# A change to a kernel

A Trainium2 kernel in Tile for eight cores. Each change is traced through the code before it is run; then its result is given, and at the end why.

## The inputs

From the reference program:

~~~python
D_MODEL = 1024
BATCH = 1
SEQ = 1024
DEPTH = 1
N_META = 16
D_MIX = D_MODEL
EPS = 1e-6
DIFF_HEADS = 4
DIFF_QK_DIM = 64
DIFF_V_DIM = 2 * DIFF_QK_DIM
DIFF_WIDTH = DIFF_HEADS * DIFF_V_DIM
ATTN_BLOCK = 128
REL_BUCKETS = 32
REL_MAX_DIST = 128
HGRN_HEADS = 4
HGRN_EXPAND = 128
HGRN_WIDTH = D_MIX - DIFF_WIDTH
HGRN_HEAD_V = HGRN_WIDTH // HGRN_HEADS
HGRN_KDIM = HGRN_HEADS * HGRN_EXPAND
HGRN_CHUNK = 16
COL_SIZES = [DIFF_HEADS * 2 * DIFF_QK_DIM,
             DIFF_HEADS * 2 * DIFF_QK_DIM,
             DIFF_WIDTH,
             HGRN_KDIM,
             HGRN_KDIM,
             HGRN_WIDTH,
             HGRN_WIDTH]
IN_COLS = sum(COL_SIZES)
SPLITS = [int(s) for s in np.cumsum(COL_SIZES)[:-1]]
D_FF = 2816
CONV_WIDTH = 3
kernel_name = "hymba_diffattn_hgrn2_convffn_layer"
_drawn_inputs = setup_float32
def setup_float32(seed: int = 0) -> dict:
    key = jax.random.key(0)
    ks = jax.random.split(key, 17)
    f32 = jnp.float32
    def nrm(k, shape, s):
        return jax.random.normal(k, shape, f32) * s
    def gain(k, shape):
        return 1.0 + 0.02 * jax.random.normal(k, shape, f32)
    return {
        "x": nrm(ks[0], (BATCH, SEQ, D_MODEL), 1.0),
        "meta_tokens": nrm(ks[1], (N_META, D_MODEL), 1.0),
        "rel_bias_table": nrm(ks[2], (REL_BUCKETS, DIFF_HEADS), 0.5),
        "hgrn_lb_logits": nrm(ks[3], (DEPTH + 1, HGRN_KDIM), 0.1),
        "ln_mix_pre": gain(ks[4], (DEPTH, D_MODEL)),
        "ln_mix_post": gain(ks[5], (DEPTH, D_MODEL)),
        "w_in": nrm(ks[6], (DEPTH, D_MODEL, IN_COLS), D_MODEL ** -0.5),
        "diff_lambda": nrm(ks[7], (DEPTH, 4, DIFF_QK_DIM), 0.1),
        "diff_subln": gain(ks[8], (DEPTH, DIFF_V_DIM)),
        "hgrn_gnorm": gain(ks[9], (DEPTH, HGRN_HEAD_V)),
        "w_out": nrm(ks[10], (DEPTH, D_MIX, D_MODEL), D_MIX ** -0.5),
        "ln_ffn_pre": gain(ks[11], (DEPTH, D_MODEL)),
        "ln_ffn_post": gain(ks[12], (DEPTH, D_MODEL)),
        "w_ffn_up": nrm(ks[13], (DEPTH, D_MODEL, 2 * D_FF), D_MODEL ** -0.5),
        "ffn_conv_w": nrm(ks[14], (DEPTH, CONV_WIDTH, 2 * D_FF), CONV_WIDTH ** -0.5),
        "ffn_conv_b": nrm(ks[15], (DEPTH, 2 * D_FF), 0.01),
        "w_ffn_down": nrm(ks[16], (DEPTH, D_FF, D_MODEL), D_FF ** -0.5),
    }
def setup_float32(seed=0):
    import zlib
    import numpy as np
    out = dict(_drawn_inputs(seed))
    spreads = {}
    factors = {'ln_mix_post': 3.299,
     'diff_subln': 4.154,
     'hgrn_gnorm': 5.17,
     'ln_ffn_pre': 3.39,
     'ln_ffn_post': 4.999,
     'ffn_conv_b': 6.939}
    for name, (base, spread) in spreads.items():
        noise = np.random.default_rng([zlib.crc32(name.encode()), seed]).standard_normal(out[name].shape)
        drawn = base * np.exp(spread * noise) if base else spread * noise
        out[name] = __import__('jax').numpy.asarray(drawn.astype(out[name].dtype))
    for name, factor in factors.items():
        out[name] = (out[name] * factor).astype(out[name].dtype)
    return out
def setup_inputs():
    return {k: jnp.asarray(v).astype(jnp.bfloat16) for k, v in setup_float32(0).items()}
~~~

## The kernel

This version passes the check below. Parts that the changes do not touch are left out, as marked.

~~~python
import math
import ml_dtypes
import numpy as np
import concourse.bass as bass
import concourse.tile as tile
from concourse import mybir
from concourse.replica_groups import get_cc_xor_peer_info
BF = mybir.dt.bfloat16
F32 = mybir.dt.float32
I16 = mybir.dt.int16
A = mybir.AluOpType
AF = mybir.ActivationFunctionType
AX = mybir.AxisListType
D = 1024
KT = 8
NM = 16
SEQ = 1024
L = NM + SEQ
FF = 2816
FS = FF // 8
EPS = 1e-6
LAM_INIT = 0.2
CL = 40.0
GROUPS = [list(range(8))]
ORDER = """
pk:0 z1 pq ek:0 ro z2 pk:1 z3 zq z4 pi z0 mg rc ei k1 k2 ek:1 em pu pv:0 chain:0 chain:1 chain:2 chain:3 ev:0
chain:4 chain:5 chain:6 chain:7 k3 pv:1 vl chain:8 chain:9 chain:10 chain:11 pg ev:1 chain:12 chain:13 chain:14 chain:15 se
eg mm rm:4 po rm:5 o1 rm:6 sg rm:7 mr:1 rm:0 ms:1 pvs:1 sp:1:0 sp:1:1 o2 rm:1 pvm:1:0 sp:1:2 pvm:1:1 rm:2 sp:1:3 o3 pvm:1:2 rm:3
sp:1:4 pvm:1:3 mr:0 mh sp:1:5 pvm:1:4 sp:1:6 pvm:1:5 sp:1:7 pvm:1:6 mq ms:0 pvs:0 pvm:1:7 on:1:0 sp:0:0 on:1:1 sp:0:1 pvm:0:0 ot:1
sp:0:2 pvm:0:1 sp:0:3 pvm:0:2 on:0:0 vtt pvm:0:3 hb on:0:1 ht ot:0 sa xoc wh:0 wh:1 wh:2 wh:3 wm:6
"""
def input_shard_spec():
    return {}
def _consts():
    ident = np.eye(128, dtype=np.float32).astype(ml_dtypes.bfloat16)
    anti = np.eye(128, dtype=np.float32)[::-1].copy().astype(ml_dtypes.bfloat16)
    d = np.arange(384) - 127
    n = np.maximum(d, 0)
    nf = np.maximum(n, 1).astype(np.float32)
    large = 16 + (np.log(nf / np.float32(16)) / np.float32(math.log(8)) * np.float32(16)).astype(np.int32)
    bucket = np.where(n < 16, n, np.minimum(large, 31))
    oneh = np.zeros((33, 384), np.float32)
    for x in range(384):
        if d[x] < 0:
            oneh[32, x] = -1e30
        else:
            oneh[bucket[x], x] += 1.0
            oneh[31, x] -= 1.0
    oneh = oneh.astype(ml_dtypes.bfloat16)
    s = np.arange(128)[:, None] % 32
    t = np.arange(32)[None, :]
    leaf = np.tile((s <= t).astype(np.int16), (1, 4))
    core = np.zeros((8, 128, 4), np.float32)
    for c in range(8):
        core[c, :, 0] = float(c % 2 == 0)
        core[c, :, 1] = float(c % 2 == 1)
        core[c, :, 2] = float(c < 4)
        core[c, :, 3] = float(c >= 4)
    return ident, anti, oneh, leaf, core
def kernel(tc, ins, outs):
    nc = tc.nc
    V, S, P, T = nc.vector, nc.scalar, nc.gpsimd, nc.tensor
    ident_np, anti_np, oneh_np, leaf_np, core_np = _consts()
    c_ident = nc.inline_tensor(ident_np, name="c_ident")
    c_anti = nc.inline_tensor(anti_np, name="c_anti")
    c_oneh = nc.inline_tensor(oneh_np, name="c_oneh")
    c_leaf = nc.inline_tensor(leaf_np, name="c_leaf")
    c_core = nc.inline_tensor(core_np, name="c_core")
    pid = nc.partition_id()
    head = pid // 2
    par = pid % 2
    own = par * 512 + NM
    oth = par * -512 + (NM + 512)
    x2 = ins["x"][0]
    w_in = ins["w_in"][0].rearrange("(k p) c -> p k c", p=128)
    wo_src = ins["w_out"][0].rearrange("(k p) c -> p k c", p=128)
    wu_src = ins["w_ffn_up"][0].rearrange("(k p) c -> p k c", p=128)
    wd_src = ins["w_ffn_down"][0].rearrange("(r f) c -> f r c", f=FS)
    out2 = outs[0][0]
    with (
        tc.sbuf_pool(name="sb", bufs=1) as sb,
        tc.psum_pool(name="psa", bufs=4) as psa,
        tc.psum_pool(name="psh", bufs=3) as psh_,
        tc.psum_pool(name="psm", bufs=1) as psm_,
        tc.tile_pool(name="dr", bufs=1, space=bass.MemoryType.DRAM) as dr,
        tc.manual_schedule(),
    ):
        def ab(name):
            return psa.tile([128, 512], F32, name=name, tag="a")
        def abh(name):
            return psa.tile([128, 1024], BF, name=name, tag="a")
        def bank(name):
            return psh_.tile([128, 512], F32, name=name, tag="h")
        def bankh(name):
            return psh_.tile([128, 1024], BF, name=name, tag="h")
        def mbank(name):
            return psm_.tile([128, 512], F32, name=name, tag="m")
        def st(shape, dt, name):
            return pool[-1].tile(shape, dt, name=name)
# ... lines 100 to 104 left out
        rG = [st([128 if j < 2 else 96, 8, 128], BF, f"rG{j}") for j in range(3)]
        rO = [st([128, 8, 512], BF, f"rO{j}") for j in range(2)]
        shared = [rS[:], rH[:], rA[:], *[r[:] for r in rX], *[r[:] for r in rG], *[r[:] for r in rO]]
        ident = st([128, 128], BF, "ident")
        anti = st([128, 128], BF, "anti")
        oneh = st([33, 384], BF, "oneh")
        leaf = st([128, 128], I16, "leaf")
        core = st([128, 4], F32, "core")
        vec1 = st([8, 128], BF, "vec1")
        vec2 = st([4, 128], BF, "vec2")
        vec = st([40, 128], BF, "vec")
        tabx = st([33, 1], BF, "tabx")
        lamv = st([128, 4, 64], BF, "lamv")
        gpost = st([128, D], BF, "gpost")
        wo = st([128, KT, D], BF, "wo")
        wu = st([128, KT, 2 * FS], BF, "wu")
        xo = st([128, KT, 130], BF, "xo")
        phase_a = tc.sbuf_pool(name="pa", bufs=1)
# ... lines 123 to 130 left out
        xm = st([16, D], BF, "xm")
        S.dma_start(out=vec1[:], in_=ins["ln_mix_pre"][0].rearrange("(k p) -> k p", p=128))
        S.dma_start(out=ident[:], in_=c_ident[:, :])
        S.dma_start(out=xm[:], in_=ins["meta_tokens"][:, :])
        S.preload_act_table_set("natural_log_exp_and_others")
        SY = nc.sync
        def ldx(k):
            SY.dma_start(out=xT[:, k, NM:L], in_=x2[:, k * 128:(k + 1) * 128], transpose=True)
        for k in range(KT):
            ldx(k)
        SY.dma_start(out=wqk[:, :, 0:64], in_=w_in[:, :, bass.ds(pid * 64, 64)])
        SY.dma_start(out=wqk[:, :, 64:128], in_=w_in[:, :, bass.ds(512 + pid * 64, 64)])
        SY.dma_start(out=wq[:], in_=w_in[:, :, bass.ds(1536 + head * 128, 128)])
        SY.dma_start(out=wi[:], in_=w_in[:, :, bass.ds(2560 + head * 128, 128)])
        SY.dma_start(out=wv[:], in_=w_in[:, :, bass.ds(1024 + head * 128, 128)])
        SY.dma_start(out=wg[:], in_=w_in[:, :, bass.ds(3072 + head * 128, 128)])
        def ldp(out, src):
            P.dma_start(out=out, in_=src)
        TH = NM + 512
        onesr = st([128, TH], BF, "onesr")
        ones = sb.tile([128, 128], BF, name="ones")
        V.memset(ones[:], 1.0)
        V.memset(onesr[:], 1.0)
        V.memset(tabx[:], 1.0)
        V.memset(vec[:], 0.0)
        ldp(wf[:], w_in[:, :, bass.ds(2048 + head * 128, 128)])
        ldp(oneh[:], c_oneh[:, :])
        ldp(tabx[0:32, :], ins["rel_bias_table"][:, bass.ds(head, 1)])
        ldp(vec2[0:2, :], ins["hgrn_lb_logits"][:, bass.ds(head * 128, 128)])
        ldp(vec2[2:3, :], ins["hgrn_gnorm"][:, :])
        ldp(vec2[3:4, :], ins["diff_subln"][:, :])
        ldp(core[:], c_core[bass.ds(pid, 1), :, :].rearrange("a p c -> (a p) c"))
        ldp(lamv[:].rearrange("p a b -> p (a b)"), ins["diff_lambda"][0].rearrange("a b -> (a b)").partition_broadcast(128))
        onef = st([1, 1], BF, "onef")
        V.memset(onef[:], 1.0)
        epsc = sb.tile([128, 1], F32, name="epsc")
# ... lines 167 to 189 left out
        with tc.collective(replica_groups=GROUPS, shared_outs=shared, sems=12) as cc:
            sems = list(cc.sems)
            def send_ag(dst, src, pat="R p f -> S p R f"):
                s = sems.pop()
                cc.remote_dma_broadcast_einops(dst, src, remote_sem=s, repeat=pat)
                cc.wait_inc(s, 16, acquire=[dst])
            def send_aa(dst, src):
                s = sems.pop()
                cc.remote_dma_broadcast_einops(dst, src, remote_sem=s, rearrange="R p S f -> S p R f")
                cc.wait_inc(s, 16, acquire=[dst])
            vt1 = sb.tile([128, 8], F32, name="vt1")
            pv = bankh("pv")
            T.transpose(pv[:, 0:8], vec1[:, :], ident[0:8, 0:8])
            V.tensor_copy(vt1[:], pv[:, 0:8])
            for k in range(KT):
                T.transpose(pv[:, 16 + k * 16:16 + (k + 1) * 16], xm[:, k * 128:(k + 1) * 128], ident[0:16, 0:16])
            V.tensor_copy(xT[:, :, 0:NM], pv[:, 16:144].rearrange("p (k t) -> p k t", t=16))
            vt2 = sb.tile([128, 4], F32, name="vt2")
            lbt = st([128, 4], F32, "lbt")
            lb = lbt[:, 2:3]
            def lower_bound():
                pv2 = bankh("pv2")
                T.transpose(pv2[:, 0:4], vec2[:, :], ident[0:4, 0:4])
                V.tensor_copy(vt2[:], pv2[:, 0:4])
                V.tensor_tensor(lbt[:, 0:1], vt2[:, 1:2], vt2[:, 0:1], A.subtract)
                V.tensor_scalar(lbt[:, 0:1], lbt[:, 0:1], CL, -CL, A.min, A.max)
                S.activation(lbt[:, 1:2], lbt[:, 0:1], AF.Exp)
                V.tensor_scalar(lbt[:, 1:2], lbt[:, 1:2], 1.0, None, A.add)
                V.reciprocal(lbt[:, 2:3], lbt[:, 1:2])
            fm = st([128, 1], F32, "fm")
            lt = st([128, 2, 64], F32, "lt")
            ls = st([128, 6], F32, "ls")
            def lam():
                lv = lamv[:].rearrange("p (a b) c -> p a b c", b=2)
                V.tensor_tensor(lt[:], lv[:, :, 0, :], lv[:, :, 1, :], A.mult)
                V.tensor_reduce(ls[:, 0:2], lt[:], axis=AX.X, op=A.add)
                S.activation(ls[:, 2:4], ls[:, 0:2], AF.Exp)
                V.tensor_tensor(ls[:, 4:5], ls[:, 3:4], ls[:, 2:3], A.subtract)
                V.tensor_scalar(ls[:, 4:5], ls[:, 4:5], -LAM_INIT, None, A.add)
                V.scalar_tensor_tensor(fm[:], ls[:, 4:5], core[:, 1:2], core[:, 0:1], A.mult, A.add)
            xg = st([128, KT, L], BF, "xg")
            psq = [ab("psq0"), ab("psq1")]
            pf = bank("pf")
            mb = mbank("mb")
            for k in range(KT):
                sq = pool[-1].tile([128, L], BF, name="sq", tag="sq", bufs=3)
                if k % 2 == 0 or k == 7:
                    S.activation(sq[:], xT[:, k, :], AF.Square)
                    V.tensor_scalar(xg[:, k, :], xT[:, k, :], vt1[:, k:k + 1], None, A.mult)
                else:
                    V.tensor_scalar(xg[:, k, :], xT[:, k, :], vt1[:, k:k + 1], None, A.mult)
                    V.tensor_tensor(sq[:], xT[:, k, :], xT[:, k, :], A.mult)
                if k == 0:
                    for i in range(3):
                        T.matmul(warm[:], ones[:], onesr[:, 0:512], start=True, stop=True)
                if k == 1:
                    pbk = ab("pbk")
                    T.matmul(pbk[0:1, 0:384], tabx[:], oneh[:], start=True, stop=True)
                    vrow = st([1, 384], BF, "vrow")
                    V.tensor_copy(vrow[:], pbk[0:1, 0:384])
                    vdr = dr.tile([1, 384], BF, name="vdr")
                    P.dma_start(out=vdr[:], in_=vrow[:])
                    va_ = vdr[:]
                if k == 3:
                    lower_bound()
                if k == 6:
                    lam()
                e = dict(start=k == 0, stop=k == KT - 1)
                T.matmul(pf[:], wf[:, k, :], xg[:, k, bass.ds(own, 512)], **e)
                T.matmul(mb[:, 16:32], wf[:, k, :], xg[:, k, 0:NM], skip_group_check=True, **e)
                T.matmul(psq[0][:], ones[:], sq[:, bass.ds(own, 512)], **e)
                T.matmul(mb[:, 0:16], ones[:], sq[:, 0:NM], start=False, stop=k == KT - 1, skip_group_check=True)
                T.matmul(psq[1][:], ones[:], sq[:, bass.ds(oth, 512)], **e)
            hk = st([128, 256], BF, "hk")
            SY.dma_start(out=hk[:], in_=bass.AP(tensor=va_.tensor, offset=va_.offset, ap=[[1, 128], [1, 256]]))
            ldp(anti[:], c_anti[:, :])
            ldp(leaf[:], c_leaf[:, :])
            P.memset(Ab[:], 0.0)
            P.memset(stH[:], 0.0)
            P.memset(stA[:], 0.0)
            for k in range(0, KT, 2):
                k_ = (k + 4) % 8
                SY.dma_start(out=wo[:, k_:k_ + 2, :], in_=wo_src[:, k_:k_ + 2, :])
            for h_ in range(2):
                SY.dma_start(out=wu[:, :, h_ * FS:(h_ + 1) * FS], in_=wu_src[:, :, bass.ds(h_ * FF + pid * FS, FS)])
            rown = st([128, TH], F32, "rown")
            roth = st([128, 512], F32, "roth")
            S.activation(rown[:, NM:TH], psq[0][:], AF.Ln, bias=epsc[:], scale=1.0 / D)
            S.activation(rown[:, 0:NM], mb[:, 0:16], AF.Ln, bias=epsc[:], scale=1.0 / D)
            S.activation(rown[:], rown[:], AF.Exp, scale=-0.5)
            rb = st([1, L], BF, "rb")
            zf = st([128, TH], F32, "zf")
            ef = st([128, TH], F32, "ef")
            l1 = st([128, TH], F32, "l1")
            lf, kk, G = zf, ef, l1
            Gc = G[:, NM:TH].rearrange("p (c t) -> p c t", t=32)
            Dl = st([128, TH], F32, "Dl")
            EQ = st([128, TH], BF, "EQ")
            EK = st([128, TH], BF, "EK")
            E0 = st([128, 512], F32, "E0")
            dec = st([128, 17], F32, "dec")
            qh = st([128, TH], F32, "qh")
            kl = st([128, TH], BF, "kl")
            ql = st([128, TH], BF, "ql")
            q0 = st([128, 512], BF, "q0")
            vm = st([16, 128], BF, "vm")
            vh = st([128, 4, 128], BF, "vh")
            zg = st([128, TH], F32, "zg")
            zc = st([128, TH], F32, "zc")
            klT = st([128, 4, 128], BF, "klT")
            klm = st([16, 128], BF, "klm")
            Sc = st([128, 16, 128], BF, "Sc")
            Se = st([128, 128], BF, "Se")
            S0 = st([128, 128], BF, "S0")
            osq = st([128, TH], BF, "osq")
            rh = st([128, TH], F32, "rh")
            mxh = st([2, 1], F32, "mxh")
            negm = st([128, 8], BF, "negm")
            negh = st([2, 1], BF, "negh")
            ptm = st([16, 2 + SEQ], BF, "ptm")
            oT = st([128, 8, 128], BF, "oT")
            ohh = st([2, 128], BF, "ohh")
            li = st([128, 9], F32, "li")
            vt = sb.tile([128, 40], F32, name="vt")
            vtb = sb.tile([128, 8], BF, name="vtb")
            sub8 = sb.tile([128, 1], F32, name="sub8")
            X = {}
            pt = {}
            def tp():
                return pool[-1].tile([128, 128], F32, name="Tp", tag="Tp", bufs=12)
            def proj_own(dst, w):
                for k in range(KT):
                    T.matmul(dst[:], w[:, k, :], xg[:, k, bass.ds(own, 512)], start=k == 0, stop=k == KT - 1)
            def meta(w, m0):
                for k in range(KT):
                    T.matmul(mb[:, m0:m0 + 16], w[:, k, :], xg[:, k, 0:NM], start=k == 0, stop=k == KT - 1,
                             skip_group_check=True)
            def mg():
                meta(wqk, 64)
                meta(wg, 48)
                for w, c0 in ((wi, 96), (wv, 224)):
                    for k in range(KT):
                        T.matmul(mb[0:16, c0:c0 + 128], xg[:, k, 0:NM], w[:, k, :], start=k == 0, stop=k == KT - 1,
                                 skip_group_check=True)
                rs()
            def z1():
                V.tensor_tensor(zf[:, NM:TH], pf[:], rown[:, NM:TH], A.mult)
                V.tensor_tensor(zf[:, 0:NM], mb[:, 16:32], rown[:, 0:NM], A.mult)
                V.tensor_scalar(zf[:], zf[:], -CL, None, A.max)
                S.activation(ef[:], zf[:], AF.Exp, scale=-1.0)
                S.activation(l1[:], ef[:], AF.Ln, bias=1.0)
                S.activation(lf[:], ef[:], AF.Ln, bias=1.0, scale=lb)
            def z2():
                V.tensor_tensor(lf[:], lf[:], l1[:], A.subtract)
                V.tensor_scalar(lf[:, 0:NM], lf[:, 0:NM], core[:, 0:1], None, A.mult)
                V.tensor_tensor_scan(G[:], onesr[:], lf[:], 0.0, A.mult, A.add)
                S.activation(kk[:], lf[:], AF.Exp)
                S.activation(kk[:], kk[:], AF.Identity, bias=-1.0)
            def z3():
                V.tensor_tensor(Dl[:, NM:TH].rearrange("p (c t) -> p c t", t=32), Gc,
                                Gc[:, :, 15:16].to_broadcast([128, 16, 32]), A.subtract)
                V.tensor_scalar(Dl[:, 0:NM], G[:, 0:NM], G[:, 7:8], None, A.subtract)
                V.tensor_tensor(dec[:, 1:16], Gc[:, 1:16, 15], Gc[:, 0:15, 15], A.subtract)
                V.tensor_tensor(dec[:, 0:1], Gc[:, 0, 15:16], G[:, 7:8], A.subtract)
                V.tensor_tensor(dec[:, 16:17], G[:, TH - 1:TH], Gc[:, 15, 15:16], A.subtract)
                S.activation(EK[:], Dl[:], AF.Exp, scale=-1.0)
                S.activation(EQ[:], Dl[:], AF.Exp)
                S.activation(dec[:], dec[:], AF.Exp)
            def ro():
                S.activation(roth[:], psq[1][:], AF.Ln, bias=epsc[:], scale=1.0 / D)
                S.activation(roth[:], roth[:], AF.Exp, scale=-0.5)
                P.tensor_copy(rb[:, 0:TH], rown[0:1, :])
                P.tensor_copy(rb[:, TH:L], roth[0:1, :])
            def pq():
                X["pq"] = bank("pq")
                proj_own(X["pq"], wq)
                meta(wq, 32)
            def zq():
                sc = -(128.0 ** -0.5)
                V.scalar_tensor_tensor(qh[:, NM:TH], X["pq"][:], sc, rown[:, NM:TH], A.mult, A.mult)
                V.scalar_tensor_tensor(qh[:, 0:NM], mb[:, 32:48], sc, rown[:, 0:NM], A.mult, A.mult)
            def z4():
                V.scalar_tensor_tensor(kl[:], EK[:], 1e30, kk[:], A.min, A.mult)
                V.scalar_tensor_tensor(ql[:], EQ[:], 1e30, qh[:], A.min, A.mult)
            def z0():
                S.activation(E0[:], G[:, NM:TH], AF.Exp)
                P.tensor_tensor(q0[:], qh[:, NM:TH], E0[:], A.mult)
            def pi():
                X["pi"] = bank("pi")
                for b in range(4):
                    for k in range(KT):
                        T.matmul(X["pi"][:, b * 128:(b + 1) * 128], xg[:, k, bass.ds(par * 512 + (NM + b * 128), 128)],
                                 wi[:, k, :], start=k == 0, stop=k == KT - 1)
            def em():
                S.activation(va_m[:, 0:128], mb[0:16, 224:352], AF.Copy, scale=rn[0:16, 0:1])
                S.copy(zg[:, 0:NM], mb[:, 48:64])
            def ei():
                S.activation(vm[:], mb[0:16, 96:224], AF.Copy, scale=rn[0:16, 0:1])
                for b in range(4):
                    S.activation(vh[:, b, :], X["pi"][:, b * 128:(b + 1) * 128], AF.Copy, scale=rno[:, b:b + 1])
            def pg():
                X["pg"] = bank("pg")
                proj_own(X["pg"], wg)
            def eg():
                S.copy(zg[:, NM:TH], X["pg"][:])
                P.tensor_tensor(zg[:], zg[:], rown[:], A.mult)
            def sg():
                V.tensor_scalar(zc[:], zg[:], -CL, None, A.max)
                S.activation(zc[:], zc[:], AF.Exp, scale=-1.0)
                S.activation(zc[:], zc[:], AF.Ln, bias=1.0)
                S.activation(zc[:], zc[:], AF.Exp, scale=-1.0)
                P.tensor_tensor(zg[:], zg[:], zc[:], A.mult)
            def k1():
                pk = bankh("pk")
                for b in range(4):
                    T.transpose(pk[:, b * 128:(b + 1) * 128], kl[:, NM + b * 128:NM + (b + 1) * 128], ident[:])
                T.transpose(pk[0:16, 512:640], kl[:, 0:NM], ident[:])
                V.tensor_copy(klT[:], pk[:, 0:512].rearrange("p (b c) -> p b c", c=128))
                V.tensor_copy(klm[:], pk[0:16, 512:640])
            def k2():
                pa = X["pa"] = bank("pa")
                for b in range(4):
                    for j in range(4):
                        c0 = NM + b * 128 + j * 32
                        T.matmul(pa[j * 32:(j + 1) * 32, b * 32:(b + 1) * 32], kl[:, c0:c0 + 32], ql[:, c0:c0 + 32],
                                 start=True, stop=True)
                T.matmul(pa[0:16, 128:144], kl[:, 0:NM], ql[:, 0:NM], start=True, stop=True)
            def k3():
                pa = X["pa"]
                for j in range(4):
                    sl = slice(j * 32, (j + 1) * 32)
                    V.copy_predicated(Ab[sl, :, sl], leaf[sl, :].rearrange("p (b t) -> p b t", t=32),
                                      pa[sl, 0:128].rearrange("p (b t) -> p b t", t=32))
                V.copy_predicated(Am[:], leaf[0:16, 0:16], pa[0:16, 128:144])
            def pu():
                T.matmul(X["pa"][:, 256:384], klm[:], vm[:], start=True, stop=True)
                X["Tp"] = tp()
                V.tensor_copy(X["Tp"][:], X["pa"][:, 256:384])
                X["pu"] = [bank("pu0"), bank("pu1"), ab("pu2"), ab("pu3")]
                for b in range(4):
                    for j in range(4):
                        T.matmul(X["pu"][j][:, b * 128:(b + 1) * 128], klT[j * 32:(j + 1) * 32, b, :],
                                 vh[j * 32:(j + 1) * 32, b, :], start=True, stop=True)
            def chain(c):
                b, j = c // 4, c % 4
                Tp = X["Tp"]
                Tn = X["Tp"] = tp()
                V.scalar_tensor_tensor(Tn[:], Tp[:], dec[:, c:c + 1], X["pu"][j][:, b * 128:(b + 1) * 128], A.mult, A.add)
                if c % 3 == 2:
                    P.tensor_scalar(Sc[:, c, :], Tp[:], dec[:, c:c + 1], None, A.mult)
                else:
                    S.activation(Sc[:, c, :], Tp[:], AF.Copy, scale=dec[:, c:c + 1])
            def se():
                V.tensor_scalar(Se[:], X["Tp"][:], dec[:, 16:17], None, A.mult)
                send_ag(rS[:], Se[:])
            def po():
                po, pom = X["po"], X["pom"] = bank("po"), bank("pom")
                T.matmul(pom[:, 0:16], vm[:], Am[:], start=True, stop=True)
                for b in range(4):
                    T.matmul(po[:, b * 128:(b + 1) * 128], vh[:, b, :], Ab[:, b, :], start=b == 0, stop=False, skip_group_check=True)
                    for j in range(4):
                        c = b * 4 + j
                        T.matmul(po[:, c * 32:(c + 1) * 32], Sc[:, c, :], ql[:, NM + c * 32:NM + (c + 1) * 32],
                                 start=False, stop=False, skip_group_check=True)
            def o1():
                po, pom = X["po"], X["pom"]
                V.tensor_scalar(S0[:], rS[:, bass.ds(head * 2, 1), :].rearrange("p a c -> p (a c)"), core[:, 1:2], None, A.mult)
                T.matmul(po[:], S0[:], q0[:], start=False, stop=True, skip_group_check=True)
                S.activation(osq[:, 0:NM], pom[:, 0:NM], AF.Square)
                S.activation(osq[:, NM:TH], po[:], AF.Square)
            def o2():
                pom = X["pom"]
                pn = bank("pn")
                T.matmul(pom[:, 16:32], ones[:], osq[:, 0:NM], start=True, stop=True)
                T.matmul(pn[:], ones[:], osq[:, NM:TH], start=True, stop=True)
                S.activation(rh[:, 0:NM], pom[:, 16:32], AF.Ln, bias=epsc[:], scale=1.0 / 128)
                S.activation(rh[:, NM:TH], pn[:], AF.Ln, bias=epsc[:], scale=1.0 / 128)
                S.activation(rh[:], rh[:], AF.Exp, scale=-0.5)
            def o3():
                gn = vt2[:, 2:3]
                V.tensor_tensor(zg[:], zg[:], rh[:], A.mult)
                V.scalar_tensor_tensor(stH[:, 0, 0:2], X["pom"][:, 14:16], gn, zg[:, 14:16], A.mult, A.mult)
                V.scalar_tensor_tensor(stH[:, 0:4, 2:130], X["po"][:].rearrange("p (b t) -> p b t", t=128), gn,
                                       zg[:, NM:TH].rearrange("p (b t) -> p b t", t=128), A.mult, A.mult)
                V.tensor_copy(stH[:, 4:8, 2:130], stH[:, 0:4, 2:130])
                send_aa(rH[:], stH[:])
            def xc(b):
                return slice(NM + b * 128, NM + (b + 1) * 128)
            def pk(i):
                X["pqk", i] = ab("pqk")
                for k in range(KT):
                    T.matmul(X["pqk", i][:], wqk[:, k, :], xg[:, k, bass.ds((own, oth)[i], 512)],
                             start=k == 0, stop=k == KT - 1)
            def rs():
                T.matmul(mb[0:16, 80:81], rb[:, 0:16], onef[:], start=True, stop=True, skip_group_check=True)
                for b in range(8):
                    T.matmul(mb[:, 81 + b:82 + b], rb[:, NM + b * 128:NM + (b + 1) * 128], onef[:], start=True, stop=True,
                             skip_group_check=True)
            def rc():
                V.tensor_copy(rno[:], mb[:, 81:85])
                V.tensor_copy(rn[0:16, 0:1], mb[0:16, 80:81])
                V.tensor_copy(rn[:, bass.ds(par * 4 + 1, 4)], mb[:, 81:85])
                V.tensor_copy(rn[:, bass.ds(par * -4 + 5, 4)], mb[:, 85:89])
            def ek(i):
                r_ = rown[:, NM:TH] if i == 0 else roth[:]
                c0 = (own, oth)[i]
                V.scalar_tensor_tensor(qT[0:64, bass.ds(c0, 512)], X["pqk", i][0:64, :], 0.125, r_[0:64, :], A.mult, A.mult)
                V.tensor_tensor(kT[0:64, bass.ds(c0, 512)], X["pqk", i][64:128, :], r_[64:128, :], A.mult)
                if i:
                    V.scalar_tensor_tensor(qT[0:64, 0:NM], mb[0:64, 64:80], 0.125, rown[0:64, 0:NM], A.mult, A.mult)
                    V.tensor_tensor(kT[0:64, 0:NM], mb[64:128, 64:80], rown[64:128, 0:NM], A.mult)
            def pv(g):
                X["pvx", g] = ab("pvx")
                for b4 in range(4):
                    for k in range(KT):
                        T.matmul(X["pvx", g][:, b4 * 128:(b4 + 1) * 128], xg[:, k, xc(4 * g + b4)], wv[:, k, :],
                                 start=k == 0, stop=k == KT - 1)
            def ev(g):
                for b in range(4 * g, 4 * g + 4):
                    S.activation(va_x[:, b, 0:128], X["pvx", g][:, (b % 4) * 128:(b % 4 + 1) * 128], AF.Copy, scale=rn[:, 1 + b:2 + b])
            def mm():
                psm = ab("psm")
                for j in range(8):
                    T.matmul(psm[:, j * 16:(j + 1) * 16], qT[:, xc(j)], kT[:, 0:NM], start=True, stop=j > 0)
                    if j == 0:
                        T.matmul(psm[:, 0:16], hk[:, 128:256], anti[:, 112:128], start=False, stop=True)
                T.matmul(psm[0:2, 256:272], qT[:, 14:16], kT[:, 0:NM], start=True, stop=False)
                T.matmul(psm[0:2, 256:272], hk[:, 14:16], anti[:, 0:16], start=False, stop=True)
                V.tensor_reduce(mxp[:, 2, :], psm[:, 0:128].rearrange("p (j t) -> p j t", t=16), axis=AX.X, op=A.max)
                V.tensor_reduce(mxh[:], psm[0:2, 256:272], axis=AX.X, op=A.max)
                V.tensor_scalar(negh[:], mxh[:], -1.0, None, A.mult)
            def rm(j):
                for pc in range(j // 4 + 1):
                    n = min(4, j + 1 - pc * 4) * 128
                    sn = ab("sn")
                    T.matmul(sn[:, 0:n], qT[:, xc(j)], kT[:, NM + pc * 512:NM + pc * 512 + n], start=True, stop=False, skip_group_check=True)
                    if pc == j // 4:
                        o = (j % 4) * 128
                        T.matmul(sn[:, o:o + 128], hk[:, 0:128], anti[:], start=False, stop=j % 4 == 0, skip_group_check=True)
                    if j > 0 and pc == (j - 1) // 4:
                        o = ((j - 1) % 4) * 128
                        T.matmul(sn[:, o:o + 128], hk[:, 128:256], anti[:], start=False, stop=True, skip_group_check=True)
                    V.tensor_reduce(mxp[:, pc, j:j + 1], sn[:, 0:n], axis=AX.X, op=A.max)
            def mr(hf):
                hs = slice(hf * 4, hf * 4 + 4)
                V.tensor_tensor(mxp[:, 0, hs], mxp[:, 0, hs], mxp[:, 2, hs], A.max)
                if hf:
                    V.tensor_tensor(mxp[:, 0, hs], mxp[:, 0, hs], mxp[:, 1, hs], A.max)
                V.tensor_scalar(negm[:, hs], mxp[:, 0, hs], -1.0, None, A.mult)
                pmr = ab("pmr")
                for j4 in range(4):
                    T.matmul(pmr[0:1, j4 * 128:(j4 + 1) * 128], negm[:, hf * 4 + j4:hf * 4 + j4 + 1], ident[:], start=True, stop=True)
                S.copy(qT[64:65, NM + hf * 512:NM + (hf + 1) * 512], pmr[0:1, :])
            def mh():
                pmh = ab("pmh")
                T.matmul(pmh[0:1, 0:2], negh[:], ident[0:2, 0:2], start=True, stop=True)
                S.copy(qT[64:65, 14:16], pmh[0:1, 0:2])
            def scores(hf, kb, dst):
                jb = max(kb, 4 * hf)
                n = (4 * hf + 4 - jb) * 128
                T.matmul(dst[:, 0:n], kT[:, xc(kb)], qT[:, NM + jb * 128:NM + jb * 128 + n], start=True, stop=False, skip_group_check=True)
                if kb >= 4 * hf:
                    T.matmul(dst[:, 0:128], anti[:], hk[:, 0:128], start=False, stop=False, skip_group_check=True)
                if jb <= kb + 1 < 4 * hf + 4:
                    o = (kb + 1 - jb) * 128
                    T.matmul(dst[:, o:o + 128], anti[:], hk[:, 128:256], start=False, stop=True, skip_group_check=True)
                p_ = st([128, n], BF, f"pt{hf}_{kb}")
                S.activation(p_[:], dst[:, 0:n], AF.Exp)
                pt[hf, kb] = (p_, jb)
            def ms(hf):
                q0c = NM + hf * 512
                pst = ab("pst")
                T.matmul(pst[0:16, 0:512], kT[:, 0:NM], qT[:, q0c:q0c + 512], start=True, stop=hf == 1, skip_group_check=True)
                if hf == 0:
                    T.matmul(pst[0:16, 0:128], anti[:, 112:128], hk[:, 128:256], start=False, stop=True, skip_group_check=True)
                S.activation(ptm[:, 2 + hf * 512:2 + (hf + 1) * 512], pst[0:16, 0:512], AF.Exp)
            def mq():
                pst = ab("pst")
                T.matmul(pst[0:16, 0:2], kT[:, 0:NM], qT[:, 14:16], start=True, stop=False)
                T.matmul(pst[0:16, 0:2], anti[:, 0:16], hk[:, 14:16], start=False, stop=True)
                S.activation(ptm[:, 0:2], pst[0:16, 0:2], AF.Exp)
            def sp(hf, kb):
                scores(hf, kb, ab("st_"))
            def pvs(hf):
                for g in range(2):
                    X["ob", hf, g] = (ab if hf else bank)("ob")
                for j in range(4 * hf, 4 * hf + 4):
                    o = X["ob", hf, (j // 2) % 2][:, (j % 2) * 129:(j % 2) * 129 + 129]
                    T.matmul(o, ptm[:, 2 + j * 128:2 + (j + 1) * 128], va_m[:], start=j % 2 == 0, stop=False, skip_group_check=True)
            def pvm(hf, kb):
                for j in range(max(kb, 4 * hf), 4 * hf + 4):
                    o = X["ob", hf, (j // 2) % 2][:, (j % 2) * 129:(j % 2) * 129 + 129]
                    p_, jb = pt[hf, kb]
                    T.matmul(o, p_[:, (j - jb) * 128:(j - jb + 1) * 128], va_x[:, kb, :], start=False, stop=kb == j,
                             skip_group_check=True)
            def on(hf, g):
                obv = X["ob", hf, g][:, 0:258].rearrange("p (b c) -> p b c", c=129)
                j0 = 4 * hf + 2 * g
                l_ = li[:, j0:j0 + 2]
                V.reciprocal(l_.unsqueeze(2), obv[:, :, 128:129])
                V.tensor_scalar(l_, l_, fm[:], None, A.mult)
                S.activation(oT[:, j0, :], obv[:, 0, 0:128], AF.Copy, scale=li[:, j0:j0 + 1])
                V.tensor_scalar(oT[:, j0 + 1, :], obv[:, 1, 0:128], li[:, j0 + 1:j0 + 2], None, A.mult)
            def ot(hf):
                ptr = abh("ptr")
                for j4 in range(4):
                    T.transpose(ptr[:, j4 * 128:(j4 + 1) * 128], oT[:, 4 * hf + j4, :], ident[:])
                for a2_ in range(2):
                    f = S.copy if a2_ == 0 else V.tensor_copy
                    f(stA[:, 4 * hf + 2 * a2_:4 * hf + 2 * a2_ + 2, 2:130],
                      ptr[:, 256 * a2_:256 * a2_ + 256].rearrange("p (b t) -> p b t", t=128))
            def hb():
                obh = ab("obh")
                T.matmul(obh[0:2, 0:129], ptm[:, 0:2], va_m[:], start=True, stop=True)
                V.reciprocal(li[0:2, 8:9], obh[0:2, 128:129])
                V.tensor_scalar(ohh[:], obh[0:2, 0:128], li[0:2, 8:9], fm[0:2, :], A.mult, A.mult)
            def ht():
                ptr = abh("ptr")
                T.transpose(ptr[:, 0:2], ohh[:], ident[0:2, 0:2])
                V.tensor_copy(stA[:, 0, 0:2], ptr[:, 0:2])
            def sa():
                send_aa(rA[:], stA[:])
            def vl():
                ldp(vec[0:8, :], ins["ln_mix_post"][0].rearrange("(k p) -> k p", p=128))
                ldp(vec[8:16, :], ins["ln_ffn_pre"][0].rearrange("(k p) -> k p", p=128))
                cw = ins["ffn_conv_w"][0]
                cb = ins["ffn_conv_b"]
                for g in range(2):
                    o = g * FF
                    ldp(vec[16 + 12 * g:22 + 12 * g, :], cw[:, bass.ds(o + pid * FS, 256)].rearrange("i (r c) -> i r c", c=128))
                    ldp(vec[22 + 12 * g:25 + 12 * g, 0:96], cw[:, bass.ds(o + pid * FS + 256, 96)])
                    ldp(vec[25 + 12 * g:27 + 12 * g, :], cb[:, bass.ds(o + pid * FS, 256)].rearrange("i (r c) -> (i r) c", c=128))
                    ldp(vec[27 + 12 * g:28 + 12 * g, 0:96], cb[:, bass.ds(o + pid * FS + 256, 96)])
                for n_ in range(2):
                    P.memset(rO[n_][:], 0.0)
            def vtt():
                pvb = abh("pvb")
                T.transpose(pvb[:, 0:40], vec[:, :], ident[0:40, 0:40])
                V.tensor_copy(vt[:], pvb[:, 0:40])
                V.tensor_copy(vtb[:], vt[:, 8:16])
                V.tensor_scalar(sub8[:], vt2[:, 3:4], 1.0 - LAM_INIT, None, A.mult)
            def wm(n):
                w_ = ab("wm")
                for _ in range(n):
                    T.matmul(w_[:], ones[:], wo[:, 4, 0:512], start=True, stop=True)
            def xoc():
                P.tensor_copy(xo[:], xT[:, :, bass.ds(pid * 128 + (NM - 2), 130)])
            hi4 = pid // 4
            def pmx_sl(i):
                return X["pmx"][i // 3][:, (i % 3) * 130:(i % 3) * 130 + 130]
            def wh(h):
                if h == 0:
                    X["pmx"] = [bank(f"pmx{i}") for i in range(3)]
                for i in range(8):
                    T.matmul(pmx_sl(i), wo[:, 4 + h, i * 128:(i + 1) * 128],
                             rH[:, bass.ds(hi4 + 2 * h, 1), :].rearrange("p a t -> p (a t)"),
                             start=h == 0 and i % 3 == 0, stop=False, skip_group_check=True)
            fns = dict(locals())
            for step in ORDER.split():
                name, *arg = step.split(":")
                fns[name](*[int(v) for v in arg])
            pool.pop()
            phase_a.__exit__(None, None, None)
            phase_b = tc.sbuf_pool(name="pb", bufs=1, reuse_waits="tile")
            pool.append(phase_b.__enter__())
            wd = [st([128 if j < 2 else 96, 8, D], BF, f"wd{j}") for j in range(3)]
            def load_wd(j):
                n = 128 if j < 2 else 96
                for r in range(0, 8, 2):
                    SY.dma_start(out=wd[j][:, r:r + 2, :], in_=wd_src[j * 128:j * 128 + n, r:r + 2, :])
            load_wd(0)
            pmx = X["pmx"]
            rAe = rA[:].rearrange("p (h e) t -> p h e t", e=2)
            od = st([128, 4, 130], BF, "od")
            ods = st([128, 4, 130], BF, "ods")
            rd = st([128, 4, 130], F32, "rd")
            mx = st([128, 4, 130], BF, "mx")
            for g in range(2):
                gs = slice(2 * g, 2 * g + 2)
                V.tensor_tensor(od[:, gs, :], rAe[:, gs, 0, :], rAe[:, gs, 1, :], A.add)
                V.tensor_tensor(ods[:, gs, :], od[:, gs, :], od[:, gs, :], A.mult)
                pd = ab("pd")
                T.matmul(pd[:, 0:260], ones[:], ods[:, gs, :], start=True, stop=True)
                S.activation(rd[:, gs, :], pd[:, 0:260].rearrange("p (a t) -> p a t", t=130), AF.Ln,
                             bias=epsc[:], scale=1.0 / 128)
                S.activation(rd[:, gs, :], rd[:, gs, :], AF.Exp, scale=-0.5)
            wm(6)
            for g in range(2):
                gs = slice(2 * g, 2 * g + 2)
                V.scalar_tensor_tensor(mx[:, gs, :], od[:, gs, :], sub8[:], rd[:, gs, :], A.mult, A.mult)
            msq = st([128, 8, 130], BF, "msq")
            tmp = st([128, 8, 130], BF, "tmp")
            for g in range(3):
                n = 3 if g < 2 else 2
                for i in range(3 * g, 3 * g + n):
                    for h in range(4):
                        T.matmul(pmx_sl(i), wo[:, h, i * 128:(i + 1) * 128], mx[:, h, :], start=False, stop=h == 3,
                                 skip_group_check=True)
                pv3 = pmx[g][:, 0:n * 130].rearrange("p (a t) -> p a t", t=130)
                S.activation(msq[:, 3 * g:3 * g + n, :], pv3, AF.Square)
                V.tensor_tensor(tmp[:, 3 * g:3 * g + n, :], pv3,
                                vt[:, 3 * g:3 * g + n].unsqueeze(2).to_broadcast([128, n, 130]), A.mult)
            def colnorm(src, name, dt):
                pn_ = ab(name)
                for i in range(8):
                    T.matmul(pn_[:, 0:130], ones[:], src[:, i, :], start=i == 0, stop=i == 7)
                r_ = st([128, 130], F32, name + "r")
                S.activation(r_[:], pn_[:, 0:130], AF.Ln, bias=epsc[:], scale=1.0 / D)
                ro = st([128, 130], dt, name + "o")
                S.activation(ro[:], r_[:], AF.Exp, scale=-0.5)
                return ro
            r1 = colnorm(msq, "n1", BF)
            h2 = st([128, 8, 130], BF, "h2")
            hsq = st([128, 8, 130], BF, "hsq")
            h2g = st([128, 8, 130], BF, "h2g")
            for g in range(2):
                gs = slice(4 * g, 4 * g + 4)
                V.tensor_tensor(tmp[:, gs, :], tmp[:, gs, :], r1[:].unsqueeze(1).to_broadcast([128, 4, 130]), A.mult)
                V.tensor_tensor(h2[:, gs, :], tmp[:, gs, :], xo[:, gs, :], A.add)
                S.activation(hsq[:, gs, :], h2[:, gs, :], AF.Square)
            r2 = colnorm(hsq, "n2", F32)
            V.tensor_tensor(h2g[:], h2[:], vtb[:].unsqueeze(2).to_broadcast([128, 8, 130]), A.mult)
            S.preload_act_table_set("gelu_apprx_tanh_and_others")
            a2 = [st([128, 2, 130], BF, f"a2{i}") for i in range(4)]
            for i in range(4):
                V.tensor_tensor(a2[i][:], h2g[:, 2 * i:2 * i + 2, :], r2[:].unsqueeze(1).to_broadcast([128, 2, 130]), A.mult)
                send_ag(rX[i][:], a2[i][:], "R p k f -> S p R k f")
            for j in (1, 2):
                V.memset(wd[j][0:1, 0, 0:1], 0.0)
                load_wd(j)
            SY.dma_start(out=gpost[:], in_=ins["ln_ffn_post"][0].partition_broadcast(128))
            h2n = st([128, D], BF, "h2n")
            ph = abh("ph")
            for i in range(8):
                T.transpose(ph[:, i * 128:(i + 1) * 128], h2[:, i, 2:130], ident[:])
            S.copy(h2n[:], ph[:])
            warm = ab("warm2")
            for i in range(8):
                T.matmul(warm[:], ones[:], wo[:, 0, 0:512], start=True, stop=True)
            def mt(t):
                j, up = t // 2, t % 2
                n = 128 if j < 2 else 96
                return up * FS + j * 128, n
            def conv_cols(t):
                j, up = t // 2, t % 2
                b0 = 16 + 12 * up
                if j < 2:
                    return [vt[:, b0 + 2 * i + j:b0 + 2 * i + j + 1] for i in range(3)], vt[:, b0 + 9 + j:b0 + 10 + j]
                return [vt[0:96, b0 + 6 + i:b0 + 7 + i] for i in range(3)], vt[0:96, b0 + 11:b0 + 12]
            def rhs(k, c):
                return rX[k // 2][:, 4 * c:4 * c + 4, k % 2, 2:130]
            stG = [st([128 if j < 2 else 96, 8, 128], BF, f"stG{j}") for j in range(3)]
            gel = [st([128 if j < 2 else 96, SEQ], BF, f"gel{j}") for j in range(3)]
            def up_mm(ts, pu):
                phl = (bank if ts[0] in (2, 4) else mbank)("phl")
                for t in ts:
                    pu[t].append(phl)
                for k in range(KT):
                    for t in ts:
                        o, n = mt(t)
                        T.matmul(phl[0:n, 2 * t:2 * t + 2], wu[:, k, o:o + n], rX[k // 2][:, 0, k % 2, 0:2],
                                 start=k == 0 and t == ts[0], stop=k == KT - 1, skip_group_check=True)
                        for c in range(2):
                            T.matmul(pu[t][c][0:n, :], wu[:, k, o:o + n], rhs(k, c), start=k == 0, stop=k == KT - 1)
            def up_post(t, pu):
                j, up = t // 2, t % 2
                o, n = mt(t)
                tap, b_ = conv_cols(t)
                u = pool[-1].tile([128, 2 + SEQ], BF, name="u", tag="u", bufs=2)
                V.tensor_copy(u[0:n, 0:2], pu[2][0:n, 2 * t:2 * t + 2])
                ac = pool[-1].tile([128, SEQ], F32, name="ac", tag="ac", bufs=2)
                cv = pool[-1].tile([128, SEQ], BF, name="cv", tag="cv", bufs=3)
                for c in range(2):
                    cs = slice(c * 512, (c + 1) * 512)
                    S.activation(u[0:n, 2 + c * 512:2 + (c + 1) * 512], pu[c][0:n, :], AF.Copy)
                    S.activation(ac[0:n, cs], pu[c][0:n, :], AF.Identity, bias=b_, scale=tap[2])
                for c in range(2):
                    cs = slice(c * 512, (c + 1) * 512)
                    V.scalar_tensor_tensor(ac[0:n, cs], u[0:n, 1 + c * 512:1 + (c + 1) * 512], tap[1], ac[0:n, cs], A.mult, A.add)
                    V.scalar_tensor_tensor(cv[0:n, cs], u[0:n, c * 512:(c + 1) * 512], tap[0], ac[0:n, cs], A.mult, A.add)
                    if not up:
                        S.activation(gel[j][:, cs], cv[0:n, cs], AF.Gelu_apprx_tanh)
                    else:
                        V.tensor_tensor(stG[j][:, 4 * c:4 * c + 4, :].rearrange("p a t -> p (a t)"), cv[0:n, cs],
                                        gel[j][:, cs], A.mult)
                if up:
                    send_aa(rG[j][:], stG[j][:])
            def two(name):
                return [ab(name + "a"), ab(name + "b")]
            pus = {0: two("pu0"), 1: two("pu1")}
            up_mm([0, 1], pus)
            up_post(0, pus[0])
            up_post(1, pus[1])
            for t in range(2, 6):
                pus[t] = [bank(f"pu{t}a"), bank(f"pu{t}b")] if t == 2 else two(f"pu{t}")
                up_mm([t], pus)
                up_post(t, pus[t])
            S.preload_act_table_set("natural_log_exp_and_others")
            py = [bank("py0"), bank("py1")]
            def down(j, r, n_):
                T.matmul(py[n_][:], rG[j][:, r, :], wd[j][:, r, n_ * 512:(n_ + 1) * 512],
                         start=j == 0 and r == 0, stop=j == 2 and r == 7)
            for j in range(2):
                for r in range(8):
                    for n_ in range(2):
                        down(j, r, n_)
            ysq = pool[-1].tile([128, 512], BF, name="ysq", tag="ysq", bufs=2)
            ysm = st([128, 4], F32, "ysm")
            yg = st([128, D], F32, "yg")
            for n_ in range(2):
                cs = slice(n_ * 512, (n_ + 1) * 512)
                for r in range(8):
                    down(2, r, n_)
                S.activation(ysq[:], py[n_][:], AF.Square, accum_out=ysm[:, n_:n_ + 1])
                V.tensor_tensor(yg[:, cs], py[n_][:], gpost[:, cs], A.mult)
            V.tensor_tensor(ysm[:, 2:3], ysm[:, 0:1], ysm[:, 1:2], A.add)
            S.activation(ysm[:, 3:4], ysm[:, 2:3], AF.Ln, bias=epsc[:], scale=1.0 / D)
            S.activation(ysm[:, 3:4], ysm[:, 3:4], AF.Exp, scale=-0.5)
            fo = [st([128, 512], BF, f"fo{i}") for i in range(2)]
            o_v = out2.rearrange("(r p) c -> p r c", p=128)
            for n_ in range(2):
                cs = slice(n_ * 512, (n_ + 1) * 512)
                V.scalar_tensor_tensor(fo[n_][:], yg[:, cs], ysm[:, 3:4], h2n[:, cs], A.mult, A.add)
            osem = [sems.pop(), sems.pop()]
            for arm in tc.SwitchCoreId([mybir.EngineType.Pool], n=128):
                rank = arm.logical % 8
                if rank:
                    peer = get_cc_xor_peer_info(arm.logical, rank, node_id_4=arm.node_id_4)
                    for n_ in range(2):
                        cc.remote_dma(rO[n_][:, rank, :], fo[n_][:], remote_sem=osem[n_], pid=peer.peer_pid, routing_id=peer.peer_routing_id,
                                      dma_engine_mask=peer.peer_dma_mask)
                else:
                    for n_ in range(2):
                        inc = 0
                        for r in range(1, 8):
                            frm = get_cc_xor_peer_info(arm.logical ^ r, r, node_id_4=arm.node_id_4)
                            inc += bin(frm.peer_dma_mask).count("1")
                        cc.wait_inc(osem[n_], inc, acquire=[rO[n_][:]])
            for n_ in range(2):
                cs = slice(n_ * 512, (n_ + 1) * 512)
                SY.dma_start(out=o_v[:, 0, cs], in_=fo[n_][:])
                SY.dma_start(out=o_v[:, 1:8, cs], in_=rO[n_][:, 1:8, :])
            phase_b.__exit__(None, None, None)
~~~

## The check

Each version is built for the chip and then run in the instruction-level simulator with its race detector on. The run must end, and the outputs must be finite and agree with the reference within bounds. A version can fail by a data race, a semaphore race, a deadlock, NaN or inf, wrong values, a read of memory that it has not written, or a refusal by the build. The simulator fills memory that was never written with NaN and refuses most reads of bytes that still belong to an earlier tile. Tile gives a tile its slot at its first write; tiles of one tag take their slots in the order in which the code first writes them, while other ready work may be reordered; a deadlock over slots is found when the kernel is built.

## Change 1, to the kernel above

~~~diff
--- before.py
+++ after.py
@@ -24,7 +24,7 @@
 GROUPS = [list(range(8))]
 ORDER = """
 pk:0 z1 pq ek:0 ro z2 pk:1 z3 zq z4 pi z0 mg rc ei k1 k2 ek:1 em pu pv:0 chain:0 chain:1 chain:2 chain:3 ev:0
-chain:4 chain:5 chain:6 chain:7 k3 pv:1 vl chain:8 chain:9 chain:10 chain:11 pg ev:1 chain:12 chain:13 chain:14 chain:15 se
+chain:4 chain:5 chain:6 chain:7 k3 pv:1 chain:8 chain:9 chain:10 chain:11 pg ev:1 chain:12 chain:13 chain:14 chain:15 se
 eg mm rm:4 po rm:5 o1 rm:6 sg rm:7 mr:1 rm:0 ms:1 pvs:1 sp:1:0 sp:1:1 o2 rm:1 pvm:1:0 sp:1:2 pvm:1:1 rm:2 sp:1:3 o3 pvm:1:2 rm:3
 sp:1:4 pvm:1:3 mr:0 mh sp:1:5 pvm:1:4 sp:1:6 pvm:1:5 sp:1:7 pvm:1:6 mq ms:0 pvs:0 pvm:1:7 on:1:0 sp:0:0 on:1:1 sp:0:1 pvm:0:0 ot:1
 sp:0:2 pvm:0:1 sp:0:3 pvm:0:2 on:0:0 vtt pvm:0:3 hb on:0:1 ht ot:0 sa xoc wh:0 wh:1 wh:2 wh:3 wm:6
@@ -272,6 +272,16 @@
                 SY.dma_start(out=wo[:, k_:k_ + 2, :], in_=wo_src[:, k_:k_ + 2, :])
             for h_ in range(2):
                 SY.dma_start(out=wu[:, :, h_ * FS:(h_ + 1) * FS], in_=wu_src[:, :, bass.ds(h_ * FF + pid * FS, FS)])
+            SY.dma_start(vec[0:8, :], ins["ln_mix_post"][0].rearrange("(k p) -> k p", p=128))
+            SY.dma_start(vec[8:16, :], ins["ln_ffn_pre"][0].rearrange("(k p) -> k p", p=128))
+            cw = ins["ffn_conv_w"][0]
+            cb = ins["ffn_conv_b"]
+            for g in range(2):
+                o = g * FF
+                SY.dma_start(vec[16 + 12 * g:22 + 12 * g, :], cw[:, bass.ds(o + pid * FS, 256)].rearrange("i (r c) -> i r c", c=128))
+                SY.dma_start(vec[22 + 12 * g:25 + 12 * g, 0:96], cw[:, bass.ds(o + pid * FS + 256, 96)])
+                SY.dma_start(vec[25 + 12 * g:27 + 12 * g, :], cb[:, bass.ds(o + pid * FS, 256)].rearrange("i (r c) -> (i r) c", c=128))
+                SY.dma_start(vec[27 + 12 * g:28 + 12 * g, 0:96], cb[:, bass.ds(o + pid * FS + 256, 96)])
             rown = st([128, TH], F32, "rown")
             roth = st([128, 512], F32, "roth")
             S.activation(rown[:, NM:TH], psq[0][:], AF.Ln, bias=epsc[:], scale=1.0 / D)
@@ -609,19 +619,6 @@
                 V.tensor_copy(stA[:, 0, 0:2], ptr[:, 0:2])
             def sa():
                 send_aa(rA[:], stA[:])
-            def vl():
-                ldp(vec[0:8, :], ins["ln_mix_post"][0].rearrange("(k p) -> k p", p=128))
-                ldp(vec[8:16, :], ins["ln_ffn_pre"][0].rearrange("(k p) -> k p", p=128))
-                cw = ins["ffn_conv_w"][0]
-                cb = ins["ffn_conv_b"]
-                for g in range(2):
-                    o = g * FF
-                    ldp(vec[16 + 12 * g:22 + 12 * g, :], cw[:, bass.ds(o + pid * FS, 256)].rearrange("i (r c) -> i r c", c=128))
-                    ldp(vec[22 + 12 * g:25 + 12 * g, 0:96], cw[:, bass.ds(o + pid * FS + 256, 96)])
-                    ldp(vec[25 + 12 * g:27 + 12 * g, :], cb[:, bass.ds(o + pid * FS, 256)].rearrange("i (r c) -> (i r) c", c=128))
-                    ldp(vec[27 + 12 * g:28 + 12 * g, 0:96], cb[:, bass.ds(o + pid * FS + 256, 96)])
-                for n_ in range(2):
-                    P.memset(rO[n_][:], 0.0)
             def vtt():
                 pvb = abh("pvb")
                 T.transpose(pvb[:, 0:40], vec[:, :], ident[0:40, 0:40])
@@ -739,6 +736,9 @@
             def rhs(k, c):
                 return rX[k // 2][:, 4 * c:4 * c + 4, k % 2, 2:130]
             stG = [st([128 if j < 2 else 96, 8, 128], BF, f"stG{j}") for j in range(3)]
+            for n_ in range(2):
+                P.memset(rO[n_][:].bitcast(F32), 0.0)
+            P.memset(stG[0][0:1, 0, 0:1], 0.0)
             gel = [st([128 if j < 2 else 96, SEQ], BF, f"gel{j}") for j in range(3)]
             def up_mm(ts, pu):
                 phl = (bank if ts[0] in (2, 4) else mbank)("phl")
~~~

### Trace

1. The hunks in order.
 - `ORDER`: the token `vl` goes from between `pv:1` and `chain:8`.
 - After the `wu` loads: ten `SY.dma_start` calls fill `vec` (SBUF, 40 x 128 bf16), and the names `cw`, `cb`, `g`, `o` appear at kernel level.
 - `def vl()` goes: its ten Pool-issued loads of `vec` and its two `P.memset(rO[n_][:], 0.0)`.
 - After `stG` is declared in phase B: two `P.memset(rO[n_][:].bitcast(F32), 0.0)` and one `P.memset(stG[0][0:1, 0, 0:1], 0.0)`.
 - No PSUM bank, pool tag, tile shape or explicit semaphore changes.

2. Is `vl` still reached? The runner does `fns[name](...)` for each token. `vl` stood once in `ORDER`, on the second line, and that line loses it. No dangling lookup remains.

3. Do the new kernel-level names shadow anything? `fns = dict(locals())` is keyed by tokens, and no token is `cw`, `cb`, `g` or `o`. The functions that use `o` assign it first: `rm` has `o = (j % 4) * 128`, `scores` has `o = (kb + 1 - jb) * 128`, `pvs` and `pvm` have `o = X["ob", ...]`, and `up_mm` and `up_post` have `o, n = mt(t)`. `g` was already a kernel-level loop variable later (`for g in range(2)`), and `pv(g)`, `ev(g)` and `on(hf, g)` take it as a parameter. Closed.

4. Rows of `vec`. The first two loads fill rows 0-7 and 8-15. For g=0 the rows are 16:22, 22:25, 25:27 and 27:28. For g=1 they are 28:34, 34:37, 37:39 and 39:40. All 40 rows are covered. The two kinds of 96-wide load leave columns 96-127 of rows 22-24, 27, 34-36 and 39 unloaded, and `V.memset(vec[:], 0.0)` wrote those. So `T.transpose(pvb[:, 0:40], vec[:, :], ident[0:40, 0:40])` reads no unwritten byte.

5. Source bounds. The widest read starts at `FF + pid * FS + 256` and runs 96. With pid=7 this is 2816 + 2464 + 256 + 96 = 5632, which is 2 * FF, the width of `ffn_conv_w` and `ffn_conv_b`. The first shape is a destination of [6,128] against a source of [3,2,128]: 768 elements on each side in the same order, as row 16 + 2i + r, which is what `conv_cols` reads (`b0 + 2 * i + j`). The positional arguments are destination, then source.

6. Is a SP-issued load legal here? The Trainium skill's DMA page ties transpose to SP and ACT, and cast and accumulate to GpSimd; a plain copy may go from SP. The inputs are bf16 from `setup_inputs`, and `vec` is BF, so nothing is cast. Offsets that depend on `pid` are already formed for SP in the preceding `wu` loads, `bass.ds(h_ * FF + pid * FS, FS)`. Descriptor counts are tiny, far below 65,535 per engine.

7. Are the loads ordered with their neighbours? The memset of `vec` is on Vector, before the projection loop, and the SP loads write the same tile, so Tile records write after write and waits. `vtt` later reads `vec` on Tensor and waits for the ten loads. The loads sit on SP behind `hk`, whose source `vdr` is written by a Pool DMA at k=1. That write depends only on `tabx` and `oneh`, so SP does not block on anything that needs `vec`. Issue order on SP is not relied on: the ten loads write disjoint bytes, and the reader waits on completion. Closed.

8. The moved memsets of `rO`. Suspicion: `rO` is in `shared`, and peers write it with `cc.remote_dma(rO[n_][:, rank, :], fo[n_][:], ...)`. Can a fast peer's write land before a slow core's memset, which would then erase it? The old place was far ahead of any such send, while the new one is in phase B, so the cross-core order must be rebuilt.

9. Follow the chain on a slow core X. Pool runs the two `rO` memsets, then the memset of `stG[0][0:1, 0, 0:1]`. In `up_post(1, ...)`, t=1 gives j=0, up=1. At c=0 Vector writes `stG[0][:, 0:4, :]`, which contains the memset element, so this is a write after a Pool write and Vector waits for Pool's third memset. Then `send_aa(rG[0][:], stG[0][:])` reads all of `stG[0]`, so X's contribution leaves after that.

10. On a peer Y, `cc.wait_inc(s, 16, acquire=[dst])` holds `rG[0]` for the full count of 16. `down(0, r, n_)` reads `rG[0][:, r, :]` for r=0..7, X's slice included. Those matmuls feed `py`, then `ysq`, `yg` and `ysm`, then `fo[n_]`, and only then the remote write of `fo[n_]` into X's `rO`. Both halves n_=0 and n_=1 need `ysm[:, 3:4]`, which needs `py[0]` and `py[1]`. So every remote write into X follows X's third Pool memset.

11. Does the third memset's completion imply that the first two have landed? It covers partition 0 alone, while the `rO` memsets cover all 128. The Trainium skill's GPSIMD page warns that consecutive Pool instructions are not a barrier between Q7 cores. It also states that an instruction completes only when all eight cores report, idle cores sending a dummy request, and a write counts as done when it has landed; the TensorE page calls GPSIMD strict FIFO per Q7. Each core therefore reports on the third only after taking its shares of the first two. `tc.manual_schedule()` and the absence of other dependencies leave the three in written order on Pool. The link holds.

12. Does the full overwrite of `stG[0]` survive? Vector's c=0 write covers blocks 0-3 and c=1 blocks 4-7, on all 128 partitions (j=0 gives n=128). The zero is replaced before the send, so no value changes.

13. Deadlock? Pool's memset of `stG[0]` is that tile's first write and may wait for phase A tiles in the same bytes. Their users were all emitted earlier and need nothing from phase B. The `a2` sends precede the memsets in the code, and peers' `rX` data depends only on their own `a2`. Vector waiting on Pool in `up_post(1)` closes no cycle, since none of Pool's three memsets needs `stG` from Vector or `rG`.

14. Legality of the memsets. `rO[n_]` is [128, 8, 512] bf16, 8 KiB per partition; seen as F32 it is [128, 8, 256], the same bytes, all zero. Pool writes SBUF, not PSUM. The start is a padded tile, so it is 4-byte aligned. The one-element memset is bf16 at partition 0. Whether the view keeps its tie to tile `rO` for dependency tracking is not visible; the argument in steps 9-11 goes through `stG`, untouched by the view.

15. Reads of `rO`. The final DMAs read `rO[n_][:, 1:8, :]` after `cc.wait_inc(osem[n_], inc, acquire=[rO[n_][:]])`, issued on Pool behind the memsets. Slots 1 to 7 come from the seven peers; slot 0 is not read. Lines 100-104, which set up `pool`, `rS`, `rH`, `rA` and `rX`, are left out and unaffected by the diff.

16. Weighing: no fault was found. The riskiest new access is the late memset of `rO` against remote writes from faster cores. `P.memset(stG[0][0:1, 0, 0:1], 0.0)` closes it, because it forces each core's `rG[0]` send behind its own memsets. What remains is builder acceptance of the bitcast view and of the reshaped loads on SP. The forecast is a pass.

Verdict before the run: it passes the check (chance of passing: 85 in 100).

### Result

The version passed the check.

## Why change 1 passed

A near version failed with a data race:

~~~text
concourse.bass_interp.WorkerRaceCondition: Worker process crashed during simulation: 1 (exit code 1)
Worker 1 raised bass_rust.RaceCondition: Multi-core race on rO0_127: prior op issued by core 0, current op issued by core 4 (detected on core 0)
WRITE(rO0_127) without proper synchronization with prior op WRITE(rO0_127) which is core 0 Pool instruction #34, but this WRITE is only synchronized with core 0 Pool instructions through #33.
Prior Instruction I-1202 :  PL Memset out=[dt.bfloat16@rO0_127_set:[[4096, 128], [1, 4096]]] mode=Const constant=0  update:S[Pool_88]++1 layer=timed_kernel
[cut]
~~~

From that version to this one:

~~~diff
--- before.py
+++ after.py
@@ -712,6 +712,4 @@
                 V.tensor_tensor(a2[i][:], h2g[:, 2 * i:2 * i + 2, :], r2[:].unsqueeze(1).to_broadcast([128, 2, 130]), A.mult)
                 send_ag(rX[i][:], a2[i][:], "R p k f -> S p R k f")
-            for n_ in range(2):
-                P.memset(rO[n_][:], 0.0)
             for j in (1, 2):
                 V.memset(wd[j][0:1, 0, 0:1], 0.0)
@@ -739,4 +737,7 @@
                 return rX[k // 2][:, 4 * c:4 * c + 4, k % 2, 2:130]
             stG = [st([128 if j < 2 else 96, 8, 128], BF, f"stG{j}") for j in range(3)]
+            for n_ in range(2):
+                P.memset(rO[n_][:].bitcast(F32), 0.0)
+            P.memset(stG[0][0:1, 0, 0:1], 0.0)
             gel = [st([128 if j < 2 else 96, SEQ], BF, f"gel{j}") for j in range(3)]
             def up_mm(ts, pu):
~~~

The place that could most easily have broken is the late zeroing of `rO`, which peers write with `cc.remote_dma(rO[n_][:, rank, :], fo[n_][:], ...)`. The rule, shown by the message, is that a peer's write must be synchronized with this core's own last write of those bytes.

In the near version the two `P.memset(rO[n_][:], 0.0)` stood after the `a2` sends, and no printed later send depended on them. Its message reports a WRITE by core 4 against core 0's Pool memset I-1202, synchronized only "through #33", while the memset is #34.

In this version `P.memset(stG[0][0:1, 0, 0:1], 0.0)` follows both memsets on Pool. Vector's write of `stG[0]` in `up_post(1, pus[1])` overlaps that element, so it waits for this third memset. `send_aa(rG[0][:], stG[0][:])` reads the result. On every peer, `cc.wait_inc(s, 16, acquire=[dst])` holds the reads of `rG[0]` in `down(0, r, n_)` until all eight senders have added 2 each. `py`, `ysm` and `fo` follow, and only then the remote write. The wait itself executes nothing; the acquired reads carry the order.

The bitcast to `F32` halves the element count, 4096 to 2048 per partition; it plays no part in the ordering. On chip the chain was not run.

The trace in hindsight. The forecast was right. Steps 8 to 11 decided it: the `stG[0]` element ties each `rG[0]` send to the memsets. Step 12 holds: the zero is the one element in block 0, and the c=0 write replaces it before the send.

Step 15 is false where it says the `wait_inc` is "issued on Pool behind the memsets": by default it executes nothing and holds no engine; later accesses to `rO[n_]`, here the final DMAs, wait. Its "Slots 1 to 7 come from the seven peers" holds only on the core whose `arm.logical % 8` is 0: each other core sends to its XOR peer at distance `rank`, which is that core, receives nothing itself, and reads its own memset's zeros from those slots.

The recounts hold: 5632, 768 elements, 40 rows, 8 KiB per half. The pass settles the doubts in step 16 about the bitcast view and the SP loads. Step 13 partly rested on unprinted slot placement.

To carry over. When a local initialisation of a buffer that peers write is moved later, check that some later send from this core depends on it and that each peer's write depends on receiving that send.
